# A change to a kernel

A Trainium2 kernel in raw Bass. Each change is traced through the code before it is run; then its result is given, and at the end why.

## The inputs

From the reference program:

~~~python
D_MODEL = 1024
BATCH = 1
SEQ = 1024
DEPTH = 1
MEM_TOKENS = 256
EPS = 1e-6
GLA_HEADS = 4
GLA_DK = 64
GLA_DV = 128
GLA_GATE_RANK = 16
GLA_GATE_NORM = 16.0
GLA_CHUNK = 64
MLA_HEADS = 8
MLA_Q_RANK = 256
MLA_KV_RANK = 128
MLA_NOPE = 64
MLA_ROPE = 32
MLA_QK = MLA_NOPE + MLA_ROPE
MLA_V = 64
ROPE_THETA = 10000.0
Q_BLOCK = 128
XA_HEADS = 4
XA_HEAD_DIM = 128
D_FF = 2816
CONV_W = 3
GLA_QK_W = GLA_HEADS * GLA_DK
GLA_V_W = GLA_HEADS * GLA_DV
MLA_OUT_W = MLA_HEADS * MLA_V
MIX_WIDTH = GLA_V_W + MLA_OUT_W
IN_SPLITS = (GLA_QK_W, GLA_QK_W, GLA_V_W, GLA_GATE_RANK, GLA_V_W, MLA_Q_RANK, MLA_KV_RANK, MLA_ROPE)
IN_WIDTH = int(sum(IN_SPLITS))
IN_SPLIT_POINTS = tuple(int(p) for p in np.cumsum(IN_SPLITS)[:-1])
DEPTH_2 = 2
CHUNK = 64
QBLOCK = 128
MAX_STREAM_OFFSET = 4096
D_SSD = D_MODEL
SSD_HEADDIM = 64
SSD_HEADS = D_SSD // SSD_HEADDIM
SSD_GROUPS = 4
D_STATE = 128
SSD_CONV = 4
SSD_CHUNK = CHUNK
D_CONV = D_MODEL
CONF_KERNEL = 31
DIFF_HEADS = 8
DIFF_DK = 64
def setup_inputs(seed=0):
    out = dict(first_inputs(seed))
    for name, value in second_inputs(seed + 1).items():
        if name != "x":
            out[name + "_2"] = value
    return out
def setup_inputs(seed=0):
    import zlib
    import numpy as np
    out = dict(_drawn_inputs(seed))
    spreads = {}
    factors = {'norm_mix': 2.765,
     'gla_out_norm': 5.186,
     'mla_q_a_norm': 8.0,
     'mla_kv_a_norm': 8.0,
     'mla_q_norm': 8.0,
     'mla_k_norm': 8.0,
     'norm_xa': 8.0,
     'norm_mem': 8.0,
     'xa_q_norm': 8.0,
     'xa_k_norm': 8.0,
     'norm_ffn': 3.36,
     'ffn_conv_b': 5.027,
     'a_conv_b_2': 25.656,
     'a_d_skip_2': 165.812,
     'a_dw_b_2': 6.758,
     'a_ln_w_2': 36.339,
     'a_ln_b_2': 64.0,
     'c_q_norm_w_2': 6.177,
     'c_k_norm_w_2': 5.464,
     'c_lq1_2': 38.576,
     'c_lk1_2': 64.0,
     'c_lq2_2': 2.827,
     'c_lk2_2': 23.245,
     'c_subln_w_2': 189.902,
     'a_norm_w_2': 4.607,
     'a_dt_bias_2': 46.655,
     'a_a_log_2': 27.16,
     'a_ssd_norm_w_2': 41.311}
    for name, (base, spread) in spreads.items():
        noise = np.random.default_rng([zlib.crc32(name.encode()), seed]).standard_normal(out[name].shape)
        drawn = base * np.exp(spread * noise) if base else spread * noise
        out[name] = __import__('jax').numpy.asarray(drawn.astype(out[name].dtype))
    for name, factor in factors.items():
        out[name] = (out[name] * factor).astype(out[name].dtype)
    return out
~~~

## The kernel

This version passes the check below. Parts that the changes do not touch are left out, as marked.

~~~python
from contextlib import ExitStack
import numpy as np
import concourse.bass as bass
from concourse import mybir
ALU = mybir.AluOpType
ACT = mybir.ActivationFunctionType
AX = mybir.AxisListType.X
F32 = mybir.dt.float32
F32R = mybir.dt.float32r
I32 = mybir.dt.int32
BF16 = mybir.dt.bfloat16
U32 = mybir.dt.uint32
P = 128
SEQ = 1024
D = 1024
KD = D // P
TT = SEQ // P
HALF = 512
# ... lines 19 to 23 left out
MLA_HEADS, MLA_NOPE, MLA_ROPE, MLA_V = 8, 64, 32, 64
MLA_QK = MLA_NOPE + MLA_ROPE
MLA_QR, MLA_KVR = 256, 128
XA_HEADS, XA_HD = 4, 128
# ... lines 28 to 69 left out
    def __call__(self, ins, wait=True):
# ... lines 71 to 77 left out
        self.before, self.per, self.base = self.n, per, trip * per
# ... lines 79 to 142 left out
class EarlySquares:
    def __init__(self, k, name):
        self.sq = [k.at(f"{name}_sq{i}", 128 + 4 * i, [P, SEQ]) for i in (0, 1)]
        self.acc = k.at(f"{name}_sum", 137, [P, SEQ])
# ... lines 147 to 151 left out
    def add(self, dve, j):
        if j == 0:
            return
        dve.wait_ge(self.squared, j + 1)
        if j > 1:
            dve.wait_ge(self.summed, j - 1)
        dve.tensor_tensor(self.acc[:], self.sq[0][:] if j == 1 else self.acc[:], self.sq[j % 2][:], ALU.add).then_inc(self.summed, 1)
class Norm:
# ... lines 160 to 177 left out
        act.activation(self.rstd, self.rstd, ACT.Exp, scale=-0.5).then_inc(self.root, 1)
    def high(self, act, j):
        act.wait_ge(self.full, KD * self.u + j + 1)
        act.activation(self.x_hi[:, j, :], self.scaled[j % 2], ACT.Copy).then_inc(self.hi, 1)
# ... lines 182 to 224 left out
class Split:
# ... lines 226 to 229 left out
    def on_scalar(self, act):
        if self.loaded is not None:
            act.wait_ge(self.loaded, 16)
        for q in range(self.kt):
            act.activation(self.x_hi[:, q, :], self.src[:, q, :], ACT.Copy).then_inc(self.hi, 1)
# ... lines 235 to 239 left out
def block_residual(k, name, x_hi, x_lo, kt, split=None, reload=None, store=None, squares=None, spill=None):
# ... lines 241 to 243 left out
    with k.nc.Block() as block:
# ... lines 245 to 282 left out
        def _(dve):
            if split is not None:
                split.on_vector(dve)
            def add(n, slot, turn):
                dve.wait_ge(k.lin_done, n + 1)
                h = k.h[:, n - a, :]
                dve.tensor_tensor(h, h, k.acc[:, slot, :], ALU.add).then_inc(summed, 1)
                dve.wait_ge(summed, n - a + (done + 1))
                dve.sem_inc(k.acc_free[slot], 1)
# ... lines 292 to 309 left out
def block_mix(k):
# ... lines 311 to 332 left out
    aux = k.aux
# ... lines 334 to 365 left out
    with k.nc.Block() as block:
# ... lines 367 to 488 left out
        def _(act):
# ... lines 490 to 492 left out
            def handler(i):
# ... lines 494 to 497 left out
                act.activation(place(MIX_ORDER[i // 2])[:, cols], L[i % 2], ACT.Copy).then_inc(s["ev_act"], 1)
# ... lines 499 to 506 left out
            for p in range(2):
# ... lines 508 to 515 left out
                act.activation(v_tok[:].rearrange("p t c -> p (t c)"), aux[:, :], ACT.Copy).then_inc(s["v_copied"], 1)
# ... lines 517 to 545 left out
        def _(dve):
# ... lines 547 to 556 left out
            for which, (row, half) in enumerate((("inv1", MLA_ROPE // 2), ("inv2", ROT // 2))):
# ... lines 558 to 561 left out
                for quarter in (0, 1):
# ... lines 563 to 572 left out
                    dve.wait_ge(angles, 2 * which + quarter + 1)
# ... lines 574 to 654 left out
    pe.matmul(out[:, own], q, keys[:, own], start=True, stop=False)
    return pe.matmul(out[:, own], ident, mask, start=False, stop=True)
def block_mla(k):
    projA, mixg = k.projA, k.projG[:, 8:12, :]
# ... lines 659 to 665 stand in the diff
    qT = [k.at(f"mla_qT{i}", (48, 120)[i], [MLA_QK, SEQ]) for i in (0, 1)]
    kT = [k.at(f"mla_kT{i}", (52, 124)[i], [MLA_QK, SEQ]) for i in (0, 1)]
    pr = k.at("mla_p", 56, [P, 2, SEQ])
    o_tok = k.at("mla_o", 80, [P, TT, H * MLA_V])
    square = k.at("mla_square", 80, [P, 3, SEQ])
    vt = [k.at(f"mla_v{i}", (96, 131)[i], [P, TT, MLA_V]) for i in (0, 1)]
    pT = k.at("mla_pT", 98, [P, 2, HALF])
    w_uq = k.at("mla_w_uq", 102, [P, 2, H * MLA_QK])
    w_ukv = k.at("mla_w_ukv", 108, [P, H * (MLA_NOPE + MLA_V)])
    k_rot = k.at("mla_k_rot", 128, [P, TT, MLA_ROPE])
    rt = k.at("mla_rt", 129, [P, 4, TT, MLA_ROPE // 2])
    st = k.at("mla_stats", 136, [P, 32, TT])
    mem_norm = Norm(k, k.mem, COLS["norm_mem"], k.mem_hi, k.mem_lo, [k.mem_scratch[:, i, :] for i in range(5)],
                    k.mem_scratch[:, 5, :], width=MEM, loaded=[k.mem_loaded] * KD, total_in=k.acc[:, 0, :])
    squares = k.squares
    acc, aux = k.acc, k.aux
    scale = MLA_QK ** -0.5
    names = ("loaded h_back squares gained sums k_turned g_hi g_lo wo_half added z_copied_pe z_copied chain chain_act stats_in stats_out "
             "qk_ready vt_done scores row_max maxed exped ring_full ring_act ring_dve pv_done o_read o_turned m_hi m_lo").split()
    s = {n: k.own(f"m_{n}") for n in names}
    cosT, sinT = k.rope[1], k.rope[0]
    gq = k.rows[:, ROWS["mla_q"]:ROWS["mla_q"] + MLA_QK]
    gk = k.rows[:, ROWS["mla_k"]:ROWS["mla_k"] + MLA_QK]
    rq, rkv, rq2, rkv2, sspe = (st[:, i, :] for i in range(5))
    ring = (aux[:, 0:HALF], aux[:, HALF:2 * HALF])
# ... lines 691 to 706 stand in the diff
    for n, (key, eng) in enumerate(ring_order()):
        counts[eng] += 1
        USE[key] = (n, eng, counts[eng])
        freed.append((eng, counts[eng]))
    def bank(key):
        return ring[USE[key][0] % 2]
# ... lines 713 to 716 left out
    def wait_full(eng, key):
        eng.wait_ge(s["ring_full"], USE[key][0] + 1)
    def wait_used(eng, key):
        eng.wait_ge(s[USE[key][1]], USE[key][2])
    def used(ins, key):
        ins.then_inc(s[USE[key][1]], 1)
    def following(h, t):
        nxt = (h, t + 1) if t + 1 < TT else (h + 1, 0)
        return nxt if nxt[0] < H else None
    def wide(ap, n):
        return ap.unsqueeze(2).broadcast_to([P, TT, n])
    def sums_of(h):
        return st[:, 26 if h % 2 == 0 else 30, :]
# ... lines 730 to 742 left out
    with k.nc.Block() as block:
        @block.sync
        def _(sp):
# ... lines 746 to 751 left out
            sp.wait_ge(s["vt_done"], H)
# ... lines 753 to 758 left out
        def _(pe):
# ... lines 760 to 775 left out
            def scores(h, t):
# ... lines 777 to 784 left out
                masked_scores(pe, acc[:, t % 2], qT[h % 2][:, t * P:(t + 1) * P], kT[h % 2], t, k.ident_h, k.mask_h).then_inc(s["scores"], 1)
            def turn(h, i):
# ... lines 787 to 790 left out
                for j, kb in enumerate(g):
                    mm = pe.transpose(bank(key)[:, j * P:(j + 1) * P], pr[:, t % 2, kb * P:(kb + 1) * P], k.ident)
                mm.then_inc(s["ring_full"], 1)
            def weigh(h, i):
                t, g = GROUPS[i]
                wait_used(pe, ("p", h, i))
                if i == 0:
                    pe.wait_ge(s["vt_done"], h + 1)
                    pe.wait_ge(s["o_read"], h + 1)
                for j, kb in enumerate(g):
                    mm = pe.matmul(aux[:, 3 * HALF + t * MLA_V:3 * HALF + (t + 1) * MLA_V], pT[:, i % 2, j * P:(j + 1) * P],
                                   vt[h % 2][:, kb, :], start=kb == 0, stop=kb == t)
                mm.then_inc(s["pv_done"], 1)
            def project(h, tp):
                if h or tp:
                    pe.wait_ge(s["z_copied"], h * 4 + tp)
                for u in range(2):
                    t, at = 2 * tp + u, 2 * HALF + u * 224
                    for q in range(2):
                        pe.matmul(aux[:, at:at + MLA_QK], projA[:, q, t * P:(t + 1) * P], w_uq[:, q, h * MLA_QK:(h + 1) * MLA_QK],
                                  start=q == 0, stop=q == 1)
                    mm = pe.matmul(aux[:, at + MLA_QK:at + 224], projA[:, 2, t * P:(t + 1) * P],
                                   w_ukv[:, h * P:(h + 1) * P], start=True, stop=True)
                mm.then_inc(s["z_copied_pe"], 1)
            def turn_qk(which, h, c):
                key = (which, h, c)
                wait_bank(pe, key)
                pe.wait_ge(s["qk_ready"], h + 1)
                x = qf if which == "q" else kf
                for j in range(4):
                    mm = pe.transpose(bank(key)[0:MLA_QK, j * P:(j + 1) * P], x[:, 4 * c + j, :], k.ident)
                mm.then_inc(s["ring_full"], 1)
            def turn_o(j):
# ... lines 824 to 828 left out
                for t in range(TT):
                    mm = pe.transpose(acc[:, j % 2, t * P:(t + 1) * P], o_tok[:, t, j * P:(j + 1) * P], k.ident)
# ... lines 831 to 841 left out
            for i in range(KD):
                wout(0, i, acc[:, i % 2], g_ready if i == 0 else None)
                if i < 4:
                    if i == 0:
                        pe.wait_ge(s["gained"], 3)
# ... lines 847 to 868 stand in the diff
                    turn_o(0)
                    turn_o(1)
                if t >= 4:
                    turn(h, i + 1)
                    weigh(h, i)
                if more and t in (5, 6):
                    turn_qk("qk"[t - 5], h + 1, 1)
# ... lines 876 to 890 left out
        def copy_turned(eng, h, i):
# ... lines 892 to 897 left out
            src, dst = bank(key)[:, 0:w], pT[:, i % 2, 0:w]
            used(eng.activation(dst, src, ACT.Copy) if USE[key][1] == ACTE else eng.tensor_copy(dst, src), key)
        @block.scalar
        def _(act):
# ... lines 902 to 904 left out
            for q in range(4):
                act.activation(m_hi[:, q, :], mixg[:, q, :], ACT.Copy).then_inc(s["g_hi"], 1)
            def estimate(which, src, dst):
                act.wait_ge(s["stats_in"], which + 1)
                act.activation(dst, src, ACT.Ln).then_inc(s["chain_act"], 1)
                act.wait_ge(s["chain_act"], which + 1)
# ... lines 911 to 924 stand in the diff
                if n >= 2:
                    h2, t2 = divmod(n - 2, TT)
                    wait_full(act, ("p", h2, FIRST_GROUP[t2 + 1] - 1))
                if h >= 2 and t == 0:
                    act.wait_ge(s["o_read"], h)
                act.activation(pr[:, t % 2, 0:w], acc[:, t % 2, 0:w], ACT.Exp, scale=scale, bias=st[:, 24 + t % 2, 0:1],
                               accum_out=sums_of(h)[:, t:t + 1]).then_inc(s["exped"], 1)
            def high(j):
                act.wait_ge(s["o_turned"], j + 1)
                act.activation(m_hi[:, j, :], acc[:, j % 2, :], ACT.Copy).then_inc(s["m_hi"], 1)
            estimate(0, st[:, 8:10, :], st[:, 0:2, :])
# ... lines 936 to 966 stand in the diff
                    mem_norm.square(act, t)
                    if t == 6:
                        mem_norm.square(act, 7)
# ... lines 970 to 983 left out
        def _(dve):
# ... lines 985 to 991 left out
            def add(part, i):
                wait_wout(dve, part, i)
                if part == 0:
                    dve.wait_ge(s["h_back"], 16 * KD)
                else:
                    dve.wait_ge(s["added"], i + 1)
                hh = k.h[:, i, :]
                src = acc[:, i % 2] if part == 0 else slots[i % 2]
                dve.tensor_tensor(hh, hh, src, ALU.add).then_inc(s["added"], 1)
            dve.wait_ge(s["sums"], 1)
            step(dve.tensor_scalar(st[:, 8, :], aux[:, 0:TT], 1.0 / MLA_QR, EPS, ALU.mult, ALU.add))
            dve.tensor_scalar(st[:, 9, :], aux[:, TT:2 * TT], 1.0 / MLA_KVR, EPS, ALU.mult, ALU.add).then_inc(s["stats_in"], 1)
# ... lines 1004 to 1008 left out
            step(dve.tensor_reduce(sspe, sq[:, :, 32:64], AX, ALU.add))
            step(dve.tensor_scalar(sspe, sspe, 1.0 / MLA_QK, EPS, ALU.mult, ALU.add))
            step(dve.tensor_tensor(sq[:, :, 64:96], kpe, gk[:, MLA_NOPE:].unsqueeze(1).broadcast_to([P, TT, 32]), ALU.mult))
            rotate(step, sq[:, :, 64:96], k_rot)
            add(0, 0)
            dve.wait_ge(s["stats_out"], 1)
            newton_rsqrt(step, st[:, 0:2, :], st[:, 8:10, :], st[:, 10:12, :])
# ... lines 1016 to 1050 stand in the diff
                if n >= 2:
                    dve.wait_ge(s["exped"], n - 1)
                dve.tensor_reduce(st[:, 28 + t % 2, 0:1], acc[:, t % 2, 0:(t + 1) * P], AX, ALU.max).then_inc(s["row_max"], 1)
                dve.wait_ge(s["row_max"], n + 1)
                dve.tensor_scalar(st[:, 24 + t % 2, 0:1], st[:, 28 + t % 2, 0:1], -scale, None, ALU.mult).then_inc(s["maxed"], 1)
            def output(h):
                dve.wait_ge(s["pv_done"], h * NG + NG)
                step(dve.reciprocal(st[:, 27, :], sums_of(h)))
                dve.tensor_tensor(o_tok[:, :, h * MLA_V:(h + 1) * MLA_V],
                                  aux[:, 3 * HALF:4 * HALF].rearrange("p (t c) -> p t c", t=TT), wide(st[:, 27, :], MLA_V),
                                  ALU.mult).then_inc(s["o_read"], 1)
            def low(j):
                dve.wait_ge(s["m_hi"], j + 1)
# ... lines 1064 to 1079 stand in the diff
                i = FIRST_GROUP[t]
                if nxt:
                    tile_max(*nxt)
                if h and t == 0:
# ... lines 1084 to 1094 stand in the diff
                if not more and t >= 2:
                    mem_norm.sum(dve, t - 1)
                if not nxt:
                    mem_norm.sum(dve, t)
# ... lines 1099 to 1122 left out
def block_cross(k):
# ... lines 1124 to 1126 left out
    q = k.at("xa_qs", 64, [P, XA_HEADS, SEQ])
    sc = k.at("xa_scratch", 80, [P, 6, SEQ])
    norm = Norm(k, k.h, COLS["norm_xa"], x_hi, x_lo, [sc[:, i, :] for i in range(5)], sc[:, 5, :], early=k.squares)
    pr = k.at("xa_p", 80, [P, 2, XA_HEADS * MEM])
    pT = k.at("xa_pT", 88, [P, 2, SEQ])
    v = k.at("xa_v", 96, [P, 2, XA_HEADS * P])
# ... lines 1133 to 1136 left out
    st = k.at("xa_st", 136, [P, 32])
    acc, aux = k.acc, k.aux
    scale = XA_HD ** -0.5
    names = ("q_squared q_total q_root q_chain v_turned v_copied k_squared k_total k_root k_normed q_normed scores maxed exped "
             "normed turned copied done split_hi split_lo").split()
    s = {n: k.own(f"x_{n}") for n in names}
    with k.nc.Block() as block:
# ... lines 1144 to 1150 left out
        def _(pe):
# ... lines 1152 to 1174 left out
            pe.wait_ge(s["q_root"], 2 * XA_HEADS)
# ... lines 1176 to 1183 left out
            pe.wait_ge(s["q_normed"], XA_HEADS)
            pe.wait_ge(s["v_copied"], 1)
            def scores(t):
                if t >= 2:
                    pe.wait_ge(s["exped"], 4 * (t - 1))
                for h in range(XA_HEADS):
                    mm = pe.matmul(acc[:, t % 2, h * MEM:(h + 1) * MEM], q[:, h, t * P:(t + 1) * P], kk[:, h, :], start=True, stop=True)
                mm.then_inc(s["scores"], 1)
            scores(0)
            for t in range(TT):
# ... lines 1194 to 1196 left out
                if t:
                    pe.wait_ge(s["copied"], t)
                for m in range(2):
                    for h in range(XA_HEADS):
                        at = m * HALF + h * P
                        mm = pe.transpose(aux[:, at:at + P], pr[:, t % 2, h * MEM + m * P:h * MEM + (m + 1) * P], k.ident)
                mm.then_inc(s["turned"], 1)
                pe.wait_ge(s["copied"], t + 1)
                if t >= 2:
                    pe.wait_ge(s["split_lo"], t - 1)
                for h in range(XA_HEADS):
                    for m in range(2):
                        mm = pe.matmul(aux[:, SEQ + (t % 2) * HALF + h * P:SEQ + (t % 2) * HALF + (h + 1) * P],
                                       v[:, m, h * P:(h + 1) * P], pT[:, t % 2, m * HALF + h * P:m * HALF + (h + 1) * P], start=m == 0, stop=m == 1)
                mm.then_inc(s["done"], 1)
        @block.scalar
        def _(act):
            norm.on_scalar(act)
            act.wait_ge(k.lin_done, ma + 4)
            act.activation(kk[:].rearrange("p h c -> p (h c)"), k.acc[:, 0, :], ACT.Copy).then_inc(k.acc_free[0], 4)
# ... lines 1217 to 1223 left out
            for j in range(XA_HEADS):
# ... lines 1225 to 1228 left out
                act.activation(sq2[:, j % 2, :], k.acc[:, n % 2, :], ACT.Square).then_inc(s["q_squared"], 1)
                if j:
                    root(j - 1)
            root(XA_HEADS - 1)
# ... lines 1233 to 1237 left out
            act.wait_ge(s["v_turned"], 1)
            act.activation(v[:].rearrange("p m c -> p (m c)"), aux[:, SEQ:2 * SEQ], ACT.Copy).then_inc(s["v_copied"], 1)
            def split(t):
                act.wait_ge(s["done"], t + 1)
# ... lines 1242 to 1248 stand in the diff
                for h in range(XA_HEADS):
# ... lines 1250 to 1255 stand in the diff
        @block.vector
        def _(dve):
            norm.on_vector(dve)
            dve.wait_ge(k.lin_done, mb)
            dve.tensor_copy(v_f[:].rearrange("p h c -> p (h c)"), k.acc[:, 1, :]).then_inc(k.acc_free[1], 4)
            step = Steps(dve, s["q_chain"])
            for j in range(XA_HEADS):
                n = a + j
                dve.wait_ge(s["q_root"], 2 * j + 2)
                dve.scalar_tensor_tensor(q[:, j, :], k.acc[:, n % 2, :], k.cols[:, COLS["xaq_norm"]:COLS["xaq_norm"] + 1], rs[:],
# ... lines 1266 to 1270 left out
            dve.scalar_tensor_tensor(kf, kf, k.cols[:, COLS["xak_norm"]:COLS["xak_norm"] + 1], krs[:], ALU.mult, ALU.mult).then_inc(s["k_normed"], 1)
            def lower(t):
                dve.wait_ge(s["split_hi"], t + 1)
# ... lines 1274 to 1290 stand in the diff
    k.release()
def block_ffn_in(k, part):
    a, b = STREAM[f"ffn_gu{part}"]
# ... lines 1294 to 1304 left out
    with k.nc.Block() as block:
# ... lines 1306 to 1321 left out
        def _(act):
# ... lines 1323 to 1325 left out
            with act.Fori(0, tiles) as i:
                act.wait_ge(k.lin_done, i * 2 + (a + 1))
                act.wait_ge(s["conved"], i + (first_tile + part + 1))
                act.activation(gate[:, 2:SEQ + 2], k.acc[:, a % 2, :], ACT.Copy).then_inc(k.acc_free[a % 2], 1)
# ... lines 1330 to 1333 left out
                act.activation(g_hi[:, i, :], prod[:], ACT.Copy).then_inc(s["hi"], 1)
        @block.vector
        def _(dve):
# ... lines 1337 to 1342 left out
            with dve.Fori(0, tiles) as i:
# ... lines 1344 to 1352 left out
                dve.tensor_tensor(prod[:], conv[:], k.acc[:, (a + 1) % 2, :], ALU.mult).then_inc(s["producted"], 1)
# ... lines 1354 to 1361 left out
    at = {"conf": lambda j, i: 3 * j + "vgz".index(i), "dt": lambda: 0, "ssd": lambda g, i: 6 * g + i}[kind](*key)
# ... lines 1363 to 1379 left out
def block_even(k):
# ... lines 1381 to 1412 left out
    acc, aux = k.acc, k.aux
    L = (acc[:, 0, 0:HALF], acc[:, 0, HALF:2 * HALF])
    U = acc[:, 1, :]
    S = [aux[:, i * HALF:(i + 1) * HALF] for i in range(4)]
# ... lines 1417 to 1450 left out
    with k.nc.Block() as block:
# ... lines 1452 to 1706 left out
        def _(act):
            norm.on_scalar(act)
            act.wait_ge(norm.lo, norm.ready[1] + KD)
            def handler(i):
# ... lines 1711 to 1715 left out
                if kind[0] == "dt":
                    act.activation(cv[0:16, 0, cols], L[c][0:16, :], ACT.Copy).then_inc(s["dt_out"], 1)
# ... lines 1718 to 1741 left out
                act.activation(dst, L[c], ACT.Copy).then_inc(s["ev_act"], 1)
# ... lines 1743 to 1776 left out
            def high(g):
# ... lines 1778 to 1781 left out
                act.activation(x_hi[:, 6:8, :] if last else y_hi[:], y[:], ACT.Copy).then_inc(s["y_hi"], 1)
# ... lines 1783 to 1788 left out
            act.activation(identr[:], k.ident, ACT.Copy).then_inc(s["consts"], 1)
            arrive(24)
            for g in range(SSD_GROUPS):
# ... lines 1792 to 1832 left out
                for i in range(2):
                    act.wait_ge(s["turned_b"], 2 * g + i + 1)
                    act.activation(btok[:, 4 * i:4 * i + 4, :].rearrange("p t c -> p (t c)"), S[i], ACT.Copy).then_inc(s["bcopied"], 1)
# ... lines 1836 to 1849 left out
            act.activation(mu[:], aux[:, 0:SEQ], ACT.Copy, scale=1.0 / D).then_inc(s["mean"], 1)
# ... lines 1851 to 1859 left out
            for j in range(KD + 1):
# ... lines 1861 to 1864 left out
                if j:
                    act.wait_ge(s["gated"], j)
                    act.activation(b_hi[:, j - 1, :], zr[(j - 1) % 2][:], ACT.Copy).then_inc(s["b_hi"], 1)
# ... lines 1868 to 1871 left out
        def _(dve):
# ... lines 1873 to 1898 left out
            def taps(n):
                for _ in range(min(n, ready[0] - done[0])):
# ... lines 1901 to 1908 left out
                    else:
                        ins = dve.scalar_tensor_tensor(uc[:, j, :] if c == CONF_K - 1 else U, src, w, U, ALU.mult, ALU.add)
# ... lines 1911 to 1967 left out
            def normalise(g):
                dve.wait_ge(s["groot"], 2 * g + 2)
                for j in range(2):
                    w = COLS["ssd_norm"] + 2 * g + j
                    dve.scalar_tensor_tensor(y[:, j, :], y[:, j, :], k.cols[:, w:w + 1], cv[:, 1, :], ALU.mult, ALU.mult).then_inc(s["ynormed"], 1)
# ... lines 1973 to 2067 left out
            def add(i):
                dve.wait_ge(k.lin_done, (oa if i < KD else ob - KD) + i + 1)
                if i == 0:
                    dve.wait_ge(s["h_back"], 16 * KD)
                hh = h2[:, i % KD, :]
                if i >= KD:
                    dve.wait_ge(s["added"], i - KD + 1)
                dve.tensor_tensor(hh, hh, slots[i % 2], ALU.add).then_inc(s["added"], 1)
# ... lines 2076 to 2105 left out
def block_diff(k):
    a, b = STREAM["odd_in"]
    H = DIFF_HEADS
    x_hi, x_lo, o = k.x_hi, k.x_lo, k.o_diff
    raw, vt0 = k.h[:, 0:3, :], k.h[:, 5, :]
    qk = (k.h[:, 3:5, :], k.at("diff_qk1", 96, [P, 2, SEQ]))
# ... lines 2112 to 2116 left out
    pT = k.at("diff_pT", 124, [P, 2, HALF])
    osb = k.at("diff_osb", 128, [P, 2, TT, P])
    st = k.at("diff_st", 136, [P, 128])
# ... lines 2120 to 2124 left out
    acc, aux = k.acc, k.aux
    scale = DIFF_DK ** -0.5
# ... lines 2127 to 2151 left out
    ACTE, DVEE = "ring_act", "ring_dve"
    USE, freed, counts = {}, [], {ACTE: 0, DVEE: 0}
    for n, (key, eng) in enumerate(ring_order()):
# ... lines 2155 to 2157 left out
    def bank(key):
        return ring[USE[key][0] % 2]
# ... lines 2160 to 2163 left out
    def wait_full(eng, key):
        eng.wait_ge(s["ring_full"], USE[key][0] + 1)
    def wait_used(eng, key):
        eng.wait_ge(s[USE[key][1]], USE[key][2])
    def used(ins, key):
        ins.then_inc(s[USE[key][1]], 1)
    def streamed(h, i, c):
        return acc[:, c, HALF:2 * HALF] if h < 2 else aux[:, 0:HALF]
    def following(h, t):
        nxt = (h, t + 1) if t + 1 < TT else (h + 1, 0)
        return nxt if 0 <= nxt[0] < H else None
# ... lines 2175 to 2178 left out
    with k.nc.Block() as block:
# ... lines 2180 to 2190 left out
        def _(pe):
            norm.on_tensor(pe)
            def part(h, i, c, qs, ready=None):
                n, slot = a + 4 * h + i, (a + i) % 2
                if qs[0] == 0:
# ... lines 2196 to 2198 left out
                    if h < 2 and idx >= 2:
                        pe.wait_ge(s["copied"], idx - 1)
                    elif idx > 16:
                        pe.wait_ge(s["copied"], idx)
# ... lines 2203 to 2219 left out
            def turn_v(h, c):
                key = ("v", h, c)
                wait_bank(pe, key)
                pe.wait_ge(s["copied"], 8 * h + 2)
# ... lines 2224 to 2227 left out
            def tokens_first(h, tp):
                key = ("zf", h, tp)
                wait_bank(pe, key)
                pe.wait_ge(s["copied"], 8 * h + 8)
                for u in range(2):
                    for j in range(2):
                        at = u * 256 + j * P
                        mm = pe.transpose(bank(key)[:, at:at + P], raw[:, j, (2 * tp + u) * P:(2 * tp + u + 1) * P], k.ident)
                mm.then_inc(s["ring_full"], 1)
            def tokens_last(h, tp):
                key = ("zb", h, tp)
                wait_bank(pe, key)
                pe.wait_ge(s["z_ready"], 4 * h + tp + 1)
                for j in range(2):
                    for u in range(2):
                        at = j * 256 + u * P
                        mm = pe.transpose(bank(key)[:, at:at + P], zts[tp % 2][:, u * 256 + j * P:u * 256 + (j + 1) * P], k.ident)
                mm.then_inc(s["ring_full"], 1)
            def turn_o(h, c):
# ... lines 2247 to 2249 left out
                for j in range(4):
                    mm = pe.transpose(bank(key)[:, j * P:(j + 1) * P], osb[:, h % 2, 4 * c + j, :], k.ident)
                mm.then_inc(s["ring_full"], 1)
            def turn(h, i):
# ... lines 2254 to 2257 left out
                for j, kb in enumerate(g):
                    mm = pe.transpose(bank(key)[:, j * P:(j + 1) * P], e[:, t % 2, 0, kb * P:(kb + 1) * P], k.ident)
                mm.then_inc(s["ring_full"], 1)
            def weigh(h, i):
# ... lines 2262 to 2265 left out
                for j, kb in enumerate(g):
                    mm = pe.matmul(weighed, pT[:, i % 2, j * P:(j + 1) * P], vt[h % 2][:, kb, :], start=kb == 0, stop=kb == t)
                mm.then_inc(s["pv_done"], 1)
            def period(h, t):
                nxt, z, own, fill = following(h, t), 0 <= h + 1 < H, 0 <= h < H, h + 2 < H
                def quarter(n):
                    if fill:
                        part(h + 2, t // 2, t % 2, range(2 * n, 2 * n + 2))
# ... lines 2274 to 2276 left out
                if nxt:
                    scores(*nxt, 0)
                if z and t < 4:
                    tokens_first(h + 1, t)
                quarter(0)
                if z and 1 <= t <= 4:
                    tokens_last(h + 1, t - 1)
                if nxt:
                    scores(*nxt, 1)
                quarter(1)
                if h >= 1 and t == 2:
                    turn_o(h - 1, 0)
                    turn_o(h - 1, 1)
                if own:
# ... lines 2291 to 2302 stand in the diff
            for h in range(-1, H):
                for t in range(TT):
                    period(h, t)
# ... lines 2306 to 2308 left out
        def _(act):
# ... lines 2310 to 2315 left out
            def evacuate(h, i, c):
# ... lines 2317 to 2322 left out
                act.activation(dst, streamed(h, i, c), ACT.Copy).then_inc(s["copied"], 1)
                if c:
                    act.wait_ge(s["copied"], 8 * h + 2 * i + 2)
# ... lines 2326 to 2330 left out
            def take(key, dst):
                wait_full(act, key)
                used(act.activation(dst, bank(key), ACT.Copy), key)
            def exponent(h, t, m):
                n = (t + 1) * P
                act.wait_ge(s["maxed"], 16 * h + 2 * t + m + 1)
                act.activation(e[:, t % 2, m, 0:n], acc[:, m, 0:n], ACT.Exp, scale=scale, bias=stat(t, m),
                               accum_out=stat(t, 2 + m)).then_inc(s["exped"], 1)
            def copy_turned(h, i):
# ... lines 2340 to 2342 left out
                used(act.activation(pT[:, i % 2, 0:w], bank(key)[:, 0:w], ACT.Copy), key)
# ... lines 2344 to 2351 left out
            def split_output(h):
                act.wait_ge(k.lin_done, b)
                act.wait_ge(s["ring_dve"], USE[("o", h, 1)][2])
                act.activation(d_hi[:, h, :], o[:, h, :], ACT.Copy).then_inc(s["od_hi"], 1)
            def period(h, t):
                nxt, z, own, fill = following(h, t), 0 <= h + 1 < H, 0 <= h < H, h + 2 < H
# ... lines 2358 to 2393 left out
            act.wait_ge(s["copied"], 2 * GATE + 2)
# ... lines 2395 to 2402 left out
        def _(dve):
# ... lines 2404 to 2408 left out
            dve.tensor_reduce(lam[:, 2 * DIFF_DK:2 * DIFF_DK + 2], lam[:, 0:2 * DIFF_DK].rearrange("p (m c) -> p m c", m=2), AX, ALU.add).then_inc(s["lam_steps"], 1)
# ... lines 2410 to 2423 left out
            def normalise(h, tp):
                zt = zts[tp % 2]
                z8 = zt.rearrange("p (g c) -> p g c", c=DIFF_DK)
                z4 = zt.rearrange("p (u g c) -> p u g c", u=2, g=4)
                z2 = zt.rearrange("p (u c) -> p u c", u=2)
                wait_used(dve, ("zf", h, tp))
                step(dve.tensor_tensor(sq, zt, zt, ALU.mult))
                step(dve.tensor_reduce(z_sum, sq.rearrange("p (g c) -> p g c", c=DIFF_DK), AX, ALU.add))
                dve.tensor_scalar(z_mean, z_sum, 1.0 / DIFF_DK, EPS, ALU.mult, ALU.add).then_inc(s["ss_in"], 1)
                step(dve.tensor_tensor(z2, z2, gains.unsqueeze(1).broadcast_to([P, 2, 256]), ALU.mult))
                hh = ROT // 2
                c4, s4 = (tb[:, 2 * tp:2 * tp + 2, :].unsqueeze(2).broadcast_to([P, 2, 4, hh]) for tb in (cosT, sinT))
                x1, x2 = z4[:, :, :, 0:hh], z4[:, :, :, hh:2 * hh]
                step(dve.tensor_tensor(rt[0], x1, c4, ALU.mult), wait=False)
                step(dve.tensor_tensor(rt[1], x2, s4, ALU.mult), wait=False)
                step(dve.tensor_tensor(rt[2], x2, c4, ALU.mult), wait=False)
                step(dve.tensor_tensor(rt[3], x1, s4, ALU.mult))
                step(dve.tensor_tensor(x1, rt[0], rt[1], ALU.subtract), wait=False)
                step(dve.tensor_tensor(x2, rt[2], rt[3], ALU.add))
                dve.wait_ge(s["ss_out"], 4 * h + tp + 1)
                newton_rsqrt(step, z_rstd, z_mean, z_t)
                dve.tensor_tensor(z8, z8, z_rstd.unsqueeze(2).broadcast_to([P, 8, DIFF_DK]), ALU.mult).then_inc(s["z_ready"], 1)
            def tile_max(h, t, m):
                n = (t + 1) * P
                dve.wait_ge(s["scores"], 16 * h + 2 * t + m + 1)
                step(dve.tensor_reduce(stat(t, 4 + m), acc[:, m, 0:n], AX, ALU.max))
                dve.tensor_scalar(stat(t, m), stat(t, 4 + m), -scale, None, ALU.mult).then_inc(s["maxed"], 1)
# ... lines 2451 to 2484 left out
            def period(h, t):
                nxt, z, own = following(h, t), 0 <= h + 1 < H, 0 <= h < H
# ... lines 2487 to 2521 left out
def program(nc, dram, out, stop=99):
    with ExitStack() as whole:
# ... lines 2524 to 2538 left out
        def sbuf(name, shape, dt=F32):
            return whole.enter_context(nc.sbuf_tensor(name, shape, dt))
        k.acc = whole.enter_context(nc.psum_tensor("acc", [P, 2, SEQ], F32))
        k.aux = whole.enter_context(nc.psum_tensor("aux", [P, 4 * HALF], F32))
# ... lines 2543 to 2560 left out
        def at(name, kib, shape, dt=F32):
            return nc.alloc_sbuf_tensor_at(name, shape, dt, offset=arena + int(kib * 1024))
        k.at = at
# ... lines 2564 to 2620 left out
def lay_out(i):
# ... lines 2622 to 2661 left out
    before = r[:, None] <= r[None, :]
# ... lines 2663 to 2666 left out
    turned = lambda p: np.asarray(p).reshape(TT, P).T
# ... lines 2668 to 2684 left out
~~~

## The check

Each version is built for the chip and then run in the instruction-level simulator with its race detector on. The run must end, and the outputs must be finite and agree with the reference within bounds. A version can fail by a data race, a semaphore race, a deadlock, NaN or inf, wrong values, a read of memory that it has not written, or a refusal by the build. The simulator fills memory that was never written with NaN and refuses most reads of bytes that still belong to an earlier tile.

## Change 1, to the kernel above

~~~diff
--- before.py
+++ after.py
@@ -659,7 +659,7 @@
     H = MLA_HEADS
     wa, wb = STREAM["w_out"]
     m_hi, m_lo = k.at("mix_hi", 0, [P, 4, SEQ], F32R), k.at("mix_lo", 16, [P, 4, SEQ], F32R)
-    zs = k.at("mla_z", 32, [P, TT, 224])
+    zs = [k.at(f"mla_z{i}", (32, 112)[i], [P, TT, 224]) for i in (0, 1)]
     sq = k.at("mla_sq", 39, [P, TT, MLA_QK])
     qf = k.at("mla_qf", 42, [P, TT, MLA_QK])
     kf = k.at("mla_kf", 45, [P, TT, MLA_QK])
@@ -691,16 +691,15 @@
     slots = (aux[:, 0:SEQ], aux[:, SEQ:2 * SEQ])
     ACTE, DVEE = "ring_act", "ring_dve"
     def ring_order():
-        for c in range(2):
-            yield ("q", 0, c), ACTE
-        for c in range(2):
-            yield ("k", 0, c), DVEE
+        for which in "qk":
+            for c in range(2):
+                yield (which, 0, c), ACTE
         for h in range(H):
             for t in range(TT):
                 yield ("p", h, FIRST_GROUP[t]), DVEE if t >= 4 else ACTE
                 for c in range(2):
                     if t in (5, 6) and h + 1 < H:
-                        yield ("qk"[t - 5], h + 1, c), (ACTE, DVEE)[t - 5]
+                        yield ("qk"[t - 5], h + 1, c), ACTE
                     if t >= 4 and c == 0:
                         yield ("p", h, FIRST_GROUP[t] + 1), ACTE
     USE, freed, counts = {}, [], {ACTE: 0, DVEE: 0}
@@ -847,22 +846,24 @@
                         pe.wait_ge(s["loaded"], 32)
                         pe.wait_ge(s["k_turned"], 1)
                     project(0, i)
+                if 3 <= i < 7:
+                    project(1, i - 3)
             for which in "qk":
                 for c in range(2):
                     turn_qk(which, 0, c)
             scores(0, 0)
             def period(h, t):
-                nxt, more = following(h, t), h + 1 < H
+                nxt, more, ahead = following(h, t), h + 1 < H, h + 2 < H
                 i = FIRST_GROUP[t]
                 if nxt:
                     scores(*nxt)
-                if more and t < 2:
-                    project(h + 1, 2 * t)
+                if ahead and t < 2:
+                    project(h + 2, 2 * t)
                 turn(h, i)
                 if h or i:
                     weigh(*((h, i - 1) if i else (h - 1, NG - 1)))
-                if more and t < 2:
-                    project(h + 1, 2 * t + 1)
+                if ahead and t < 2:
+                    project(h + 2, 2 * t + 1)
                 if more and t in (5, 6):
                     turn_qk("qk"[t - 5], h + 1, 0)
                 if not nxt:
@@ -911,14 +912,14 @@
                 act.activation(dst, dst, ACT.Exp, scale=-0.5).then_inc(s["stats_out"], 1)
             def copy_projected(h, tp):
                 act.wait_ge(s["z_copied_pe"], h * 4 + (tp + 1))
-                if h and tp == 0:
-                    act.wait_ge(s["vt_done"], h)
-                act.activation(zs[:, 2 * tp:2 * tp + 2, :], aux[:, 2 * HALF:2 * HALF + 448].rearrange("p (t c) -> p t c", t=2),
+                if h >= 2 and tp == 0:
+                    act.wait_ge(s["vt_done"], h - 1)
+                act.activation(zs[h % 2][:, 2 * tp:2 * tp + 2, :], aux[:, 2 * HALF:2 * HALF + 448].rearrange("p (t c) -> p t c", t=2),
                                ACT.Copy).then_inc(s["z_copied"], 1)
-            def copy_q(h, c):
-                key = ("q", h, c)
+            def copy_qk(which, h, c):
+                key = (which, h, c)
                 wait_full(act, key)
-                used(act.activation(qT[h % 2][:, c * HALF:(c + 1) * HALF], bank(key)[0:MLA_QK, :], ACT.Copy), key)
+                used(act.activation((qT if which == "q" else kT)[h % 2][:, c * HALF:(c + 1) * HALF], bank(key)[0:MLA_QK, :], ACT.Copy), key)
             def exponent(h, t):
                 n, w = TT * h + t, (t + 1) * P
                 act.wait_ge(s["maxed"], n + 1)
@@ -936,31 +937,34 @@
             for tp in range(4):
                 copy_projected(0, tp)
             estimate(1, st[:, 16:18, :], st[:, 18:20, :])
-            for c in range(2):
-                copy_q(0, c)
+            for tp in range(4):
+                copy_projected(1, tp)
+            for which in "qk":
+                for c in range(2):
+                    copy_qk(which, 0, c)
             exponent(0, 0)
             def period(h, t):
-                nxt, more = following(h, t), h + 1 < H
+                nxt, more, ahead = following(h, t), h + 1 < H, h + 2 < H
                 i = FIRST_GROUP[t]
-                if more and t < 2:
-                    copy_projected(h + 1, 2 * t)
+                if more and t == 0:
+                    estimate(h + 2, st[:, 16:18, :], st[:, 18:20, :])
+                if ahead and t < 2:
+                    copy_projected(h + 2, 2 * t)
                 if t < 4:
                     copy_turned(act, h, i)
                 if nxt:
                     exponent(*nxt)
-                if more and t < 2:
-                    copy_projected(h + 1, 2 * t + 1)
-                if more and t == 5:
-                    copy_q(h + 1, 0)
+                if ahead and t < 2:
+                    copy_projected(h + 2, 2 * t + 1)
+                if more and t in (5, 6):
+                    copy_qk("qk"[t - 5], h + 1, 0)
                 if not nxt:
                     high(0)
                     high(1)
                 if t >= 4:
                     copy_turned(act, h, i + 1)
-                if more and t == 5:
-                    copy_q(h + 1, 1)
-                if more and t == 3:
-                    estimate(h + 2, st[:, 16:18, :], st[:, 18:20, :])
+                if more and t in (5, 6):
+                    copy_qk("qk"[t - 5], h + 1, 1)
                 if not more and t < 7:
                     if t == 0:
                         act.wait_ge(k.mem_loaded, 16)
@@ -1016,35 +1020,47 @@
             step(dve.tensor_tensor(st[:, 2:4, :], st[:, 0:2, :], st[:, 0:2, :], ALU.mult))
             dve.tensor_scalar(st[:, 2:4, :], st[:, 2:4, :], 1.0 / MLA_QK, None, ALU.mult).then_inc(s["o_read"], 1)
             dve.wait_ge(s["o_read"], 1)
-            zq, zk, zv = zs[:, :, 0:MLA_QK], zs[:, :, MLA_QK:MLA_QK + MLA_NOPE], zs[:, :, MLA_QK + MLA_NOPE:224]
-            def mean_squares(h):
+            def z_of(h):
+                z = zs[h % 2]
+                return z[:, :, 0:MLA_QK], z[:, :, MLA_QK:MLA_QK + MLA_NOPE], z[:, :, MLA_QK + MLA_NOPE:224]
+            def q_squares(h):
+                zq, zk, zv = z_of(h)
                 dve.wait_ge(s["z_copied"], h * 4 + 4)
                 step(dve.tensor_tensor(sq[:], zq, zq, ALU.mult))
                 step(dve.tensor_reduce(st[:, 12, :], sq[:], AX, ALU.add))
+            def k_squares(h):
+                zq, zk, zv = z_of(h)
                 step(dve.tensor_tensor(sq[:, :, 0:MLA_NOPE], zk, zk, ALU.mult))
                 step(dve.tensor_reduce(st[:, 13, :], sq[:, :, 0:MLA_NOPE], AX, ALU.add))
                 step(dve.tensor_tensor(st[:, 12:14, :], st[:, 12:14, :], st[:, 2:4, :], ALU.mult))
                 step(dve.tensor_scalar(st[:, 16, :], st[:, 12, :], EPS, None, ALU.add))
                 dve.tensor_tensor(st[:, 17, :], st[:, 13, :], sspe, ALU.add).then_inc(s["stats_in"], 1)
-            def gain_and_rotate(h):
+            def q_gain(h):
+                zq, zk, zv = z_of(h)
+                if h:
+                    wait_full(dve, ("q", h - 1, 1))
                 step(dve.tensor_tensor(qf[:], zq, gq.unsqueeze(1).broadcast_to([P, TT, MLA_QK]), ALU.mult))
+            def q_rotate(h):
                 rotate(step, qf[:, :, MLA_NOPE:], qf[:, :, MLA_NOPE:])
+            def k_gain(h):
+                zq, zk, zv = z_of(h)
+                if h:
+                    wait_full(dve, ("k", h - 1, 1))
                 step(dve.tensor_tensor(kf[:, :, 0:MLA_NOPE], zk, gk[:, 0:MLA_NOPE].unsqueeze(1).broadcast_to([P, TT, MLA_NOPE]), ALU.mult))
-            def normalise(h):
                 dve.wait_ge(s["stats_out"], h + 2)
                 newton_rsqrt(step, st[:, 18:20, :], st[:, 16:18, :], st[:, 20:22, :])
+            def q_scale(h):
                 step(dve.tensor_tensor(kf[:, :, MLA_NOPE:], k_rot[:], wide(st[:, 19, :], MLA_ROPE), ALU.mult))
                 step(dve.tensor_tensor(st[:, 18:20, :], st[:, 18:20, :], st[:, 0:2, :], ALU.mult))
                 step(dve.tensor_tensor(qf[:], qf[:], wide(st[:, 18, :], MLA_QK), ALU.mult))
+            def k_scale(h):
                 dve.tensor_tensor(kf[:, :, 0:MLA_NOPE], kf[:, :, 0:MLA_NOPE], wide(st[:, 19, :], MLA_NOPE), ALU.mult).then_inc(s["qk_ready"], 1)
             def values(h):
+                zq, zk, zv = z_of(h)
                 if h >= 2:
                     dve.wait_ge(s["pv_done"], NG * (h - 1))
                 dve.tensor_tensor(vt[h % 2][:], zv, wide(rkv, MLA_V), ALU.mult).then_inc(s["vt_done"], 1)
-            def copy_k(h, c):
-                key = ("k", h, c)
-                wait_full(dve, key)
-                used(dve.tensor_copy(kT[h % 2][:, c * HALF:(c + 1) * HALF], bank(key)[0:MLA_QK, :]), key)
+            PREPARE = (q_gain, q_rotate, k_gain, q_scale, k_scale, values)
             def tile_max(h, t):
                 n = TT * h + t
                 dve.wait_ge(s["scores"], n + 1)
@@ -1064,16 +1080,21 @@
                 dve.tensor_tensor(m_lo[:, j, :], acc[:, j % 2, :], m_hi[:, j, :].bitcast(F32), ALU.subtract).then_inc(s["m_lo"], 1)
             add(0, 1)
             add(0, 2)
-            mean_squares(0)
+            q_squares(0)
+            k_squares(0)
             add(0, 3)
-            gain_and_rotate(0)
+            q_gain(0)
+            q_rotate(0)
             add(0, 4)
-            normalise(0)
+            k_gain(0)
+            q_scale(0)
+            k_scale(0)
+            add(0, 5)
             values(0)
-            for i in (5, 6, 7):
-                add(0, i)
-            for c in range(2):
-                copy_k(0, c)
+            add(0, 6)
+            q_squares(1)
+            k_squares(1)
+            add(0, 7)
             tile_max(0, 0)
             def period(h, t):
                 nxt, more = following(h, t), h + 1 < H
@@ -1084,11 +1105,10 @@
                     output(h - 1)
                 if t >= 4:
                     copy_turned(dve, h, i)
-                if more and 2 <= t <= 5:
-                    (mean_squares, gain_and_rotate, normalise, values)[t - 2](h + 1)
-                if more and t == 6:
-                    copy_k(h + 1, 0)
-                    copy_k(h + 1, 1)
+                if more and t < 6:
+                    PREPARE[t](h + 1)
+                if h + 2 < H and t >= 6:
+                    (q_squares, k_squares)[t - 6](h + 2)
                 if not nxt:
                     low(0)
                     low(1)
@@ -1242,7 +1262,7 @@
                 act.activation(x_hi[:, 0:XA_HEADS, t * P:(t + 1) * P],
                                aux[:, SEQ + (t % 2) * HALF:SEQ + (t % 2 + 1) * HALF].rearrange("p (h c) -> p h c", h=XA_HEADS),
                                ACT.Copy).then_inc(s["split_hi"], 1)
-            for t in range(TT):
+            def exponents(t):
                 act.wait_ge(s["maxed"], t + 1)
                 if t >= 2:
                     act.wait_ge(s["turned"], t - 1)
@@ -1250,6 +1270,12 @@
                     act.activation(pr[:, t % 2, h * MEM:(h + 1) * MEM], acc[:, t % 2, h * MEM:(h + 1) * MEM], ACT.Exp, scale=scale,
                                    bias=st[:, 4 * (t % 2) + h:4 * (t % 2) + h + 1],
                                    accum_out=st[:, 8 + 4 * (t % 2) + h:8 + 4 * (t % 2) + h + 1]).then_inc(s["exped"], 1)
+            exponents(0)
+            for t in range(TT):
+                if t + 1 < TT:
+                    exponents(t + 1)
+                act.wait_ge(s["turned"], t + 1)
+                act.activation(pT[:, t % 2, :], aux[:, 0:SEQ], ACT.Copy).then_inc(s["copied"], 1)
                 if t:
                     split(t - 1)
             split(TT - 1)
@@ -1274,17 +1300,22 @@
                 cols = slice(t * P, (t + 1) * P)
                 dve.tensor_tensor(x_lo[:, 0:XA_HEADS, cols], aux[:, SEQ + (t % 2) * HALF:SEQ + (t % 2 + 1) * HALF].rearrange("p (h c) -> p h c", h=XA_HEADS),
                                   x_hi[:, 0:XA_HEADS, cols].bitcast(F32), ALU.subtract).then_inc(s["split_lo"], 1)
-            for t in range(TT):
+            def tile_max(t):
                 r = t % 2
                 dve.wait_ge(s["scores"], t + 1)
-                step(dve.tensor_reduce(st[:, 16:20], acc[:, r, :].rearrange("p (h c) -> p h c", h=XA_HEADS), AX, ALU.max))
-                dve.tensor_scalar(st[:, 4 * r:4 * r + 4], st[:, 16:20], -scale, None, ALU.mult).then_inc(s["maxed"], 1)
+                step(dve.tensor_reduce(st[:, 16 + 8 * r:20 + 8 * r], acc[:, r, :].rearrange("p (h c) -> p h c", h=XA_HEADS), AX, ALU.max))
+                dve.tensor_scalar(st[:, 4 * r:4 * r + 4], st[:, 16 + 8 * r:20 + 8 * r], -scale, None, ALU.mult).then_inc(s["maxed"], 1)
+            def normalise(t):
+                r = t % 2
                 dve.wait_ge(s["exped"], 4 * (t + 1))
                 step(dve.reciprocal(st[:, 20:24], st[:, 8 + 4 * r:12 + 4 * r]))
                 pv = pr[:, r, :].rearrange("p (h c) -> p h c", h=XA_HEADS)
                 dve.tensor_tensor(pv, pv, st[:, 20:24].unsqueeze(2).broadcast_to([P, XA_HEADS, MEM]), ALU.mult).then_inc(s["normed"], 1)
-                dve.wait_ge(s["turned"], t + 1)
-                dve.tensor_copy(pT[:, r, :], aux[:, 0:SEQ]).then_inc(s["copied"], 1)
+            tile_max(0)
+            for t in range(TT):
+                if t + 1 < TT:
+                    tile_max(t + 1)
+                normalise(t)
                 if t:
                     lower(t - 1)
             lower(TT - 1)
@@ -2291,12 +2322,12 @@
                     turn(h, FIRST_GROUP[t])
                 if own and t >= 4:
                     turn(h, FIRST_GROUP[t] + 1)
+                quarter(2)
                 if own:
                     weigh(h, FIRST_GROUP[t])
-                quarter(2)
+                quarter(3)
                 if own and t >= 4:
                     weigh(h, FIRST_GROUP[t] + 1)
-                quarter(3)
             for i in range(4):
                 for c in range(2):
                     part(0, i, c, range(KD), norm.ready if (i, c) == (0, 0) else None)
~~~

### Trace

1. Hunks in order.
- `zs` becomes two SBUF tensors, at 32 and 112 KiB, [P, 8, 224] fp32.
- `ring_order`: the "k" keys move from DVEE to ACTE (`ring_act`).
- PE: `project(1, i - 3)` joins the prologue; `period` projects head h+2 (aux bank 2, `z_copied`, `z_copied_pe`).
- ACT: `copy_projected` writes `zs[h % 2]` and waits `vt_done >= h-1`; `copy_qk` writes qT and kT; `estimate(h + 2)` moves from t=3 to t=0.
- DVE: preparation is split into `PREPARE` at t=0..5; `q_squares`/`k_squares(h + 2)` at t=6,7; new `wait_full` in `q_gain`, `k_gain`; `copy_k` removed.
- block_cross: ACT runs `exponents(t + 1)` ahead and takes the `pT` copy; DVE runs `tile_max(t + 1)` ahead, maxima in `st[:, 16:20]` or `st[:, 24:28]`.
- block_diff: `quarter(2)`, `quarter(3)` each move before a `weigh`.

2. Space of `zs[1]`: 8·224·4 = 7168 B, so 112 to 119 KiB. `w_ukv` at 108 is 1024·4 B, ending at 112. `qT[1]` starts at 120. No other tensor that `block_mla` places with `k.at` overlaps. `copy_projected(1, 0..3)` writes it, and `q_squares(1)` waits `z_copied >= 8` before reading.

3. MLA prologue, cycle? PE order: i=3 has project(0,3), then project(1,0), waiting `z_copied >= 4`; i=6 has project(1,3), waiting 7. ACT order: copies of head 0, `estimate(1)` (`stats_in >= 2`), copies of head 1. project(1,1) at i=4 needs `z_copied >= 5`, so estimate(1), so `k_squares(0)`. That needs `add(0,2)` and `z_copied >= 4`, both reached by PE at i=3. `k_gain(0)` follows `add(0,4)`, which needs wout(0,4), issued before project(1,1). `q_squares(1)` follows `add(0,6)` and needs project(1,3), issued right after wout(0,6); wout(0,7) plausibly needs add(0,5), already done. The waits inside `wout` are left out. The printed chain has no loop.

4. Stats rows. `k_squares(1)` rewrites `st[:, 16:18]` in the prologue. Their last readers are estimate(1) and `newton_rsqrt` in `k_gain(0)`, which waits `stats_out >= 2` and runs through `step`. `estimate(2)` at (0,0) writes `st[:, 18:20]` after `stats_in >= 3`. The last reader of row 19 is `k_scale(0)`, which does not wait on itself, but stepped DVE instructions lie between it and the `stats_in` increment, and the DVE queue is strict FIFO (the Trainium skill, "PSUM — Partial Sum Buffer"). In the steady state: `k_scale(h+1)` at t=4, `k_squares(h+2)` at t=7, estimate at (h+1, 0), `k_gain(h+2)` at (h+1, 2) waiting `stats_out >= h+4`. For the last head 7: squares at (5,7) give `stats_in` 9, `estimate(8)` at (6,0) waits 9. The counts agree.

5. `zs` reuse. `copy_projected(h+2, 0)` at (h,0) waits `vt_done >= h+1`, which is `values(h)`, issued at (h-1, 5) after `q_gain`, `k_gain` and squares of head h. For h=0 it is the prologue `values(0)`. The buffer is free by that wait. `project(2,0)` waits `z_copied >= 8`, and `project(7,3)` at (5,1) waits 31, met by the copies in sequence.

6. `qf`/`kf`. `q_gain(h+1)` at (h,0) overwrites `qf`, which the transposes ("q", h, c) read; `wait_full(dve, ("q", h - 1, 1))` closes it, and the "k" wait does the same for `kf`. Keys for head 0 and for heads 1..7 exist in `USE`. `qk_ready` fires at t=4, before `turn_qk` at t=5.

7. Ring order on ACT. At t=5,6 the ring yields p(i) to DVE, qk c=0, p(i+1), qk c=1 to ACT. ACT issues `copy_qk(…,0)`, `copy_turned(i + 1)`, `copy_qk(…,1)`: the same order, so `ring_act` counts match. Removing `copy_k` removes its waits on the DVE; `kT` now has ACT as writer. `scores` waits are left out (777 to 784); a wait through `wait_used` follows the engine in `USE`. Does ACT overwrite `kT[(h+1)%2]` before scores of head h-1 end? Its `wait_full` names a transpose issued after those matmuls, and matmuls complete in order.

8. ACT against DVE on aux in the head loop: bank 2 has only ACT as reader, ring banks one reader per key, bank 3 the DVE in `output`. At (h,0) ACT now begins with the estimate, waiting on DVE at (h-1,7), which needs `z_copied` from (h-1,1). All these point backwards.

9. block_cross, cycle? PE loop lines 1194 to 1196 are left out; three lines fit `scores(t + 1)` under an `if` and a wait on `normed`. Trip 0: DVE tile_max(0), tile_max(1) needing `scores >= 2`, then normalise(0). If scores(1) is issued before the `normed` wait, all proceeds; if after, the DVE would block. `scores(0)` standing before the loop points to look-ahead, and the printed lines after the gap hold no `scores` call. Trip 1: scores(2) waits `exped >= 4`; ACT `exponents(2)` waits `maxed >= 3` and `turned >= 1`. PE reaches scores(2) after `copied >= 1`, which ACT issues before exponents(2). DVE tile_max(2) precedes normalise(1) and lower(0); lower(0) needs split(0), issued by ACT after copy 1, which needs `turned >= 2`, from normalise(1). PE waits `split_lo >= 1` only at t=2. Last trip 7 has no look-ahead. The chain runs forward.

10. block_cross stats. `tile_max(t + 1)` writes bias `st[:, 4r:4r+4]`, last read by exponents(t-1); `scores >= t+2` implies `exped >= 4t`, which covers it. `exponents(t + 1)` overwrites the sums `st[:, 8+4r:12+4r]` and `pr[:, r]` of tile t-1; `turned >= t` follows the transposes of t-1, which follow normalise(t-1). Columns 24:28 lie within [P, 32] and clear of 20:24. `st[:, 20:24]` is rewritten by the next reciprocal with the stepped `tile_max` between; at t=7 only `lower(5)` lies between normalise(6) and normalise(7). Is that write after read ordered? lower(5) waits `split_hi >= 6`; ACT issues split(5) after waiting `turned >= 7`, and transposes 6 follow normalise(6). The semaphores order it.

11. `pT` copy on ACT: fp32 PSUM read of two banks into SBUF, a legal form already used for `v`. It overwrites `pT[:, t % 2]`, read by the matmuls of t-2; `turned >= t+1` names later PE work. Transposes t+1 wait `copied >= t+1`. PSUM collisions: ACT reads aux banks 0,1 alone. `acc[:, r]` is read by the DVE, then by ACT after `maxed`. Bank 2+(t%2): split then lower by `split_hi`, and matmuls t+2 wait `split_lo`. Nothing collides.

12. block_diff. `quarter` runs `part`, writing `streamed` (acc upper halves for h<2, else aux bank 0). Moving it between `turn` and `weigh` splits no group within one `weigh`, but `quarter(3)` previously followed both weighs, while `quarter(2)` already sat inside the open group for t>=4. Would `part` clear the bits of `weighed`? Only `qs[0] == 0` would start a group, which is quarter(0). `weighed` and the waits of `part` are partly left out. ACT's evacuation now gets its data earlier, and the `copied` waits stand under `qs[0] == 0`, unmoved. No new dependence shows.

13. Weighing. No printed line gives a certain fault. The open points are the unseen waits in `scores` for `kT`, in `wout`, and lines 1194 to 1196. The riskiest new access is `q_gain`/`k_gain` overwriting `qf`/`kf` earlier, closed by the two `wait_full` lines, and next the `zs[h % 2]` write, closed by `vt_done >= h - 1`. The version is expected to pass; a race would be the likeliest alternative.

Verdict before the run: it passes the check (chance of passing: 77 in 100).

### Result

The version passed the check. It also gave the right result on a Trainium2 chip.

## Why change 1 passed

A near version failed with a data race:

~~~text
RaceCondition: Single-core race (core 0)
WRITE(xa_st_5923) without proper synchronization with prior op READ(xa_st_5923) which is DVE instruction #612, but this WRITE is only synchronized with DVE instructions through #611.
Prior Instruction I-6849 : DVE TensorScalarPtr wait:S[x_q_chain]>=1 out=[dt.float32@xa_st_5923_set:[[32, 128], [1, 4]]] in=[dt.float32@xa_st_5923_set+16:[[32, 128], [1, 4]], -0.08838834764831845] op0=AluOpType.mult reverse0=False op1=AluOpType.bypass reverse1=False apply_transpose=False is_tensor_scalar_addr=False is_scalar_tensor_tensor=False is_tensor_tensor_scan=False negate_second_output=False  update:S[x_maxed]++1
[cut]
~~~

From that version to this one:

~~~diff
--- before.py
+++ after.py
@@ -1304,6 +1304,6 @@
                 r = t % 2
                 dve.wait_ge(s["scores"], t + 1)
-                step(dve.tensor_reduce(st[:, 16:20], acc[:, r, :].rearrange("p (h c) -> p h c", h=XA_HEADS), AX, ALU.max))
-                dve.tensor_scalar(st[:, 4 * r:4 * r + 4], st[:, 16:20], -scale, None, ALU.mult).then_inc(s["maxed"], 1)
+                step(dve.tensor_reduce(st[:, 16 + 8 * r:20 + 8 * r], acc[:, r, :].rearrange("p (h c) -> p h c", h=XA_HEADS), AX, ALU.max))
+                dve.tensor_scalar(st[:, 4 * r:4 * r + 4], st[:, 16 + 8 * r:20 + 8 * r], -scale, None, ALU.mult).then_inc(s["maxed"], 1)
             def normalise(t):
                 r = t % 2
~~~

The fragile place is `tile_max` in `block_cross`. The change issues `tile_max(0)` and `tile_max(1)` back to back on the DVE. Each ends in a `tensor_scalar` that reads the maxima and increments `s["maxed"]`, which the DVE does not wait on there. In the kernel before the change the same columns 16:20 were safe, because `dve.wait_ge(s["exped"], 4 * (t + 1))` followed that read and implies `maxed`.

The near version kept `st[:, 16:20]` for both slots. The message names the prior read: the TensorScalarPtr at `+16`, four columns wide, updating `x_maxed`, after `x_q_chain>=1`, hence trip 0. The message is cut before the write, but the only printed writer of those columns is the `tensor_reduce`, next issued in `tile_max(1)`, whose only wait is `scores >= 2`, reached without `maxed`.

The rule comes from the message: on the DVE a write needs a semaphore order, or an explicit drain, after an earlier read on its own engine, and queue order alone does not count. The Trainium skill, "VectorE: DVE Perf Modes", measures read after write, not this case; harm on the chip is not run.

`st[:, 16 + 8 * r:20 + 8 * r]` separates the slots into 16:20 and 24:28. A slot returns two tiles later behind `scores >= t + 1`; `scores(t)` waits `exped >= 4 * (t - 1)`, and those exponents waited `maxed >= t - 1`, the old read.

The trace in hindsight. The forecast was right. Steps 9 and 10 decided it, but step 10 checked the maxima columns only for bounds and for overlap with 20:24 ("Columns 24:28 lie within [P, 32] and clear of 20:24") and never asked why the slots differ. Its bias argument, `scores >= t+2` implying `exped >= 4t`, also covers their reuse. Step 4 did not close row 19 by queue order alone: the ACT write waits on `stats_in >= 3`, which a DVE instruction later than `k_scale(0)` increments, and the message counts a write as synchronized "through" a numbered DVE instruction. Steps 3, 7, 9 and 12 rested on left-out lines, step 9 on a guess about `scores(t + 1)`. The pass settles these for the checker: no deadlock, no race on `kT`, no lost sum in `weighed`.

To carry over. When a change hoists a stage one trip ahead so that two copies run back to back on one engine, check each scratch column for a write after a read whose completion semaphore the engine has not waited on; the race detector does not count queue order alone between a DVE read and a later DVE write.
